# A change to a kernel

A Trainium2 kernel in Tile. Each change is traced through the code before it is run; then its result is given, and at the end why.

## The inputs

From the reference program:

~~~python
D_MODEL = 1024
BATCH = 1
SEQ = 1024
DEPTH = 2
GRID_W = 64
CTX_LEN = 256
FOURIER_W = D_MODEL // 4
FOURIER_GC = 64
FOURIER_GROUPS = FOURIER_W // FOURIER_GC
DIFF_HD = 64
DIFF_VD = 2 * DIFF_HD
DIFF_HEADS = (D_MODEL - FOURIER_W) // DIFF_VD
QK_W = DIFF_HEADS * 2 * DIFF_HD
V_W = DIFF_HEADS * DIFF_VD
EVEN_IN_W = FOURIER_W + 2 * QK_W + V_W
DIFF_SCALE = DIFF_HD ** -0.5
Q_BLOCK = 128
ROPE_BASE = 10000.0
ROPE_FREQS = DIFF_HD // 4
S5_W = D_MODEL // 2
S5_GC = 16
S5_GROUPS = S5_W // S5_GC
S5_STATE = 64
GMLP_W = D_MODEL // 2
GMLP_GC = 128
GMLP_GROUPS = GMLP_W // GMLP_GC
CHUNK = 128
ODD_IN_W = S5_W + 2 * GMLP_W
MIX_W = D_MODEL
FFN_W = 4 * D_MODEL
LN_EPS = 1e-5
ALPHA = (2 * DEPTH) ** 0.25
BETA = (8 * DEPTH) ** -0.25
N_EVEN = (DEPTH + 1) // 2
N_ODD = DEPTH // 2
kernel_name = 'hybrid_fourier_diffattn_s5_gmlp_diffusion_trunk'
_first_inputs = setup_inputs
_narrow_inputs = setup_inputs
~~~

The reference program's inputs, by name, type and shape:

~~~text
x: float32 [1, 1024, 1024]
c: float32 [1, 1024]
ctx: float32 [1, 256, 1024]
c_ctx: float32 [1024]
w_mod: float32 [2, 1024, 6144]
b_mod: float32 [2, 6144]
w_out: float32 [2, 1024, 1024]
b_out: float32 [2, 1024]
ln_mix_g: float32 [2, 1024]
ln_mix_b: float32 [2, 1024]
w_ffn1: float32 [2, 1024, 4096]
b_ffn1: float32 [2, 4096]
w_ffn2: float32 [2, 4096, 1024]
b_ffn2: float32 [2, 1024]
ln_ffn_g: float32 [2, 1024]
ln_ffn_b: float32 [2, 1024]
w_in_ab: float32 [1, 1024, 2560]
lam_q1: float32 [1, 64]
lam_k1: float32 [1, 64]
lam_q2: float32 [1, 64]
lam_k2: float32 [1, 64]
subln_g: float32 [1, 128]
w_in_cd: float32 [1, 1024, 1536]
s5_lam_re: float32 [1, 2, 32, 64]
s5_lam_im: float32 [1, 2, 32, 64]
s5_log_dt: float32 [1, 2, 32]
s5_b_re: float32 [1, 2, 32, 64, 16]
s5_b_im: float32 [1, 2, 32, 64, 16]
s5_c_re: float32 [1, 2, 32, 16, 64]
s5_c_im: float32 [1, 2, 32, 16, 64]
s5_d: float32 [1, 512]
w_glu: float32 [1, 512, 512]
b_glu: float32 [1, 512]
w_sp: float32 [1, 4, 128, 128]
b_sp: float32 [1, 4, 128]
~~~

## The kernel

This version passes the check below. Parts that the changes do not touch are left out, as marked.

~~~python
import math
from contextlib import ExitStack
from itertools import islice
import numpy as np
import concourse.bass as bass
import concourse.tile as tile
from concourse import mybir
import concourse._compat as _compat
def _warn_once_fixed(msg, *args, **kwargs):
    kwargs.pop("level", None)
_compat.warn_once_per_call_stack = _warn_once_fixed
_compat.log.warn_once_per_call_stack = _warn_once_fixed
# ... lines 13 to 20 left out
OP = mybir.AluOpType
# ... lines 22 to 25 left out
L = 1024
LC = 256
NT = 10
# ... lines 29 to 35 left out
def consts():
# ... lines 37 to 42 left out
    cf = np.stack([c, c], axis=2).reshape(L, 64)
    sf = np.stack([-s, s], axis=2).reshape(L, 64)
    rope = np.stack([cf, sf], axis=1).reshape(128, 8, 2, 64)
# ... lines 46 to 62 left out
class Prog:
    def __init__(self, tc, A, ctx, stop=None):
        self.tc, self.nc, self.A, self.ctx, self.stop = tc, tc.nc, A, ctx, stop
        self.nq = 0
    def pool(self, name, bufs=1, side=None, space=None, ctx=None):
        kw = dict(name=name, bufs=bufs)
        if side:
            kw["side"] = side
        if space is not None:
            kw["space"] = space
        if space is not DR:
            kw["reuse_waits"] = "tile"
        return (ctx or self.ctx).enter_context(self.tc.tile_pool(**kw))
    def dma(self, out, in_):
        return self.nc.sync.dma_start(out, in_)
    def behind(self):
        return self.tc.issue_after(self.last.ins)
    def mm3(self, out, ah, al, bh, bl, first=True, last=True):
        m = self.nc.tensor.matmul
        m(out, ah, bh, start=first, stop=False)
        m(out, ah, bl, start=False, stop=False)
        m(out, al, bh, start=False, stop=last)
    def hi(self, eng, out, in_):
        nc = self.nc
        if eng == "a":
            nc.scalar.activation(out, in_, AF.Copy)
        elif eng == "v":
            nc.vector.tensor_copy(out, in_)
        else:
            nc.gpsimd.tensor_scalar(out, in_, 1.0, 0.0, op0=OP.mult, op1=OP.add)
    def lo(self, eng, out, in_, hi):
        e = self.nc.vector if eng == "v" else self.nc.gpsimd
        e.tensor_tensor(out, in_, hi.bitcast(F32), op=OP.subtract)
    def split(self, hi, lo, in_, eh="a", el="v"):
        self.hi(eh, hi, in_)
        self.lo(el, lo, in_, hi)
    def rsqrt_(self, out, var, tmp):
        nc = self.nc
        nc.scalar.activation(tmp, var, AF.Sqrt, bias=self.eps)
# ... lines 102 to 111 left out
    def setup(self):
        nc, A = self.nc, self.A
        self.cst = self.pool("cst")
        self.dram = self.pool("dram", space=DR)
        c = self.cst
# ... lines 117 to 146 left out
    def mod_pe(self, l, c0, wp, pp):
        nc, A = self.nc, self.A
        ps = [pp.tile([128, 512], F32, name="mps", bufs=4) for _ in range(4)]
        for kt in range(8):
            w = wp.tile([128, 2048], F32, name="wm", bufs=3)
# ... lines 152 to 154 left out
            for b in range(4):
                nc.tensor.matmul(ps[b][:2], self.sil[:, kt], w[:, b * 512:(b + 1) * 512], start=kt == 0, stop=kt == 7)
        row = wp.tile([2, 2048], F32, name="mrow", bufs=1)
        for b in range(4):
            nc.scalar.activation(row[:, b * 512:(b + 1) * 512], ps[b][:2], AF.Copy)
# ... lines 160 to 165 left out
    def xn(self, pool, x, bufs=3):
        mv = self.ln_stats(pool, x)
        xn = pool.tile([128, 1024], F32, name="xn", bufs=bufs)
        self.nc.vector.tensor_scalar(xn, x, mv[:, 0:1], mv[:, 3:4], op0=OP.subtract, op1=OP.mult)
        return xn
    def p0(self):
        nc, A, tc = self.nc, self.A, self.tc
        self.hTc = ExitStack()
        hp = self.pool("hT", side="left", ctx=self.hTc)
        self.hTh = hp.tile([128, 8, TOK], F32R, name="hTh")
        self.hTl = hp.tile([128, 8, TOK], F32R, name="hTl")
        self.foc = ExitStack()
        fp = self.pool("fo", side="right", ctx=self.foc)
        with ExitStack() as c:
            p = self.pool("p0", side="right", ctx=c)
            pp = self.pool("p0p", space=PS, ctx=c)
            raw = {}
            wm = {}
            order = (0, 1, 2, 3, 4, 5, 6, 7, 8, 9)
            def load_x(j):
# ... lines 186 to 188 left out
                raw[j] = x
# ... lines 190 to 196 left out
            lp = p.tile([64, 2], F32, name="lp")
            le = p.tile([128, 2], F32, name="le")
            ps = [pp.tile([128, 512], F32, name="mps", bufs=4) for _ in range(4)]
            def mod_k(kt):
                for b in range(4):
                    nc.tensor.matmul(ps[b][:2], self.sil[:, kt], wm[kt, b // 2][:, b % 2 * 512:b % 2 * 512 + 512], start=kt == 0, stop=kt == 7)
# ... lines 203 to 257 left out
        nc, A = self.nc, self.A
# ... lines 259 to 272 left out
    def fourier(self):
        nc, A = self.nc, self.A
        with ExitStack() as c:
# ... lines 276 to 280 left out
            def channels(j):
                ps = pp.tile([128, 512], F32, name="zps", bufs=3)
# ... lines 283 to 294 left out
            def rows(a, P):
# ... lines 296 to 301 left out
                def mirror():
                    lo = 1 if a == 0 else 0
# ... lines 304 to 358 left out
            for a in range(2):
                ps = pp.tile([128, 256], F32, name="P", bufs=4)
# ... lines 361 to 370 left out
        w = self.WR[h, q] = self.aw.tile([128, 2, 384], F32, name="wr", bufs=2)
# ... lines 372 to 374 left out
    def split_w(self, h, q):
        wh = self.aw.tile([128, 2, 384], F32R, name="wh", bufs=4)
        wl = self.aw.tile([128, 2, 384], F32R, name="wl", bufs=4)
        self.W[h, q] = wh, wl
        self.split(wh, wl, self.WR[h, q], "a", WLO)
    def attention(self):
        nc, A = self.nc, self.A
        with ExitStack() as c:
# ... lines 383 to 386 left out
            sub = p.tile([128, 128], F32, name="sub")
# ... lines 388 to 396 left out
            def build_c(h):
                kh = p.tile([128, 2, LC], F32R, name="kch", bufs=2)
                kl = p.tile([128, 2, LC], F32R, name="kcl", bufs=2)
                K = KR[h].rearrange("p j c a d -> p j c (a d)")
# ... lines 401 to 406 left out
            def build_k(h, cc):
# ... lines 408 to 410 left out
                K = KR[h].rearrange("p j c a d -> p j c (a d)")
# ... lines 412 to 440 left out
            def score(s, cc):
# ... lines 442 to 445 left out
                if cc == 0:
                    s.B = pp.tile([128, 2, LC], F32, name="B", bufs=1)
# ... lines 448 to 496 left out
                s.on = p.tile([128, 128], F32, name="on", bufs=1)
# ... lines 498 to 519 left out
            def z_out(h, j, z):
# ... lines 521 to 529 left out
                cf = rope[:, j, None, 0].to_broadcast([128, 4, 64])
# ... lines 531 to 543 left out
            N = len(seq)
# ... lines 545 to 551 left out
            def part(n, h, i, o):
# ... lines 553 to 605 left out
        p, A = self.py, self.A
# ... lines 607 to 612 left out
        nc, A = self.nc, self.A
# ... lines 614 to 617 left out
            self.wo.append([p.tile([128, 4, 1024], F32R, name=f"wo{z}") for z in "hl"])
# ... lines 619 to 631 left out
    def mod_rows(self, l, p, pp, tag, bufs, j0=0, j1=48):
# ... lines 633 to 643 left out
    def small(self, p):
        return p.tile([128, 8], F32, name="sc", bufs=6)
    def rstd(self, o):
        self.nc.scalar.activation(o, o, AF.Sqrt, bias=self.eps, scale=1.0 / 1024)
        self.nc.vector.reciprocal(o, o)
    def add_res(self, t, src, res, sc, G=None, eng="v"):
# ... lines 650 to 655 left out
    def post(self, t, g, b, scr, sc, tmp=None):
        nc = self.nc
        V = nc.vector
        V.tensor_scalar(sc[:, 1:2], sc[:, 0:1], -1.0 / 1024, None, op0=OP.mult)
        nc.scalar.activation(scr, t, AF.Square, bias=sc[:, 1:2], accum_out=sc[:, 2:3])
# ... lines 661 to 669 left out
    def norm_stats(self, t, scr, sc):
        nc = self.nc
        V = nc.vector
        V.tensor_scalar(sc[:, 5:6], sc[:, 4:5], -1.0 / 1024, None, op0=OP.mult)
        nc.scalar.activation(scr, t, AF.Square, bias=sc[:, 5:6], accum_out=sc[:, 6:7])
# ... lines 675 to 682 left out
    def gate_rows(self, p, l, j0, s, bias, G=None, GB=None, by=1 / ALPHA):
        G = G if G is not None else p.tile([128, 1024], F32, name="G", bufs=1)
# ... lines 685 to 687 left out
        self.nc.gpsimd.tensor_tensor(GB, G, GB, op=OP.mult)
# ... lines 689 to 691 left out
    def h_group(self, p, pp, xns, oh, ol, vi, sc, sh, tag="tps", ef="v", el="v", th="hf"):
        nc = self.nc
        n = len(xns) * 128
        for kt in range(8):
# ... lines 696 to 709 left out
    def p2(self):
        nc, A = self.nc, self.A
        self.h2c, self.h2cc, self.pxc = ExitStack(), ExitStack(), ExitStack()
        hp = self.pool("h2x", side="right", ctx=self.h2c)
        self.h2 = {0: (hp.tile([128, 8, L], F32R, name="h2h"), hp.tile([128, 8, L], F32R, name="h2l"))}
        m = self.modT[0]
        cx, cp, co, ct = self.pxc, ExitStack(), ExitStack(), ExitStack()
        px = self.pool("p2x", side="right", ctx=cx)
        po = self.pool("p2o", side="right", space=PS, ctx=co)
        pp = self.pool("p2p", side="left", space=PS, ctx=cp)
# ... lines 720 to 745 left out
        def hg(a, pp=pp, tag="tps"):
# ... lines 747 to 755 left out
        def prod(j):
# ... lines 757 to 763 left out
            for kt in range(8):
                h, l = yt[j, kt // 4]
                wh, wl = self.wo[kt // 4]
                for n in range(2):
                    ns = slice(n * 512, (n + 1) * 512)
# ... lines 769 to 793 left out
        self.ffw = self.ff_weights(0)
        self.ffw[1](0, 0)
        self.accc = ExitStack()
        self.acc = self.pool("acc", side="left", ctx=self.accc).tile([128, NT, 1024], F32, name="acc")
# ... lines 798 to 804 left out
    def ff_psum(self, i):
        self.ffp = (self.ffp if i else ()) + (self.pool(f"ffp{i}", side="left", space=PS, ctx=self.ffc),)
    def ff_weights(self, l, G2=None):
        nc, A = self.nc, self.A
        w1v = A["w_ffn1"][l].rearrange("(k p) n -> p k n", p=128)
        cf, self.ffc = ExitStack(), ExitStack()
        p = self.pool("ffw", side="left", ctx=cf)
        W1, W2 = {}, {}
        def pair(k, q=None):
            return [(q or p).tile([128, 512], F32R, name=f"{k}{z}", bufs=4 if q else 3) for z in "hl"]
        def load(i, f, el="v", raw=None, to=None):
            for q in range(2):
                w = raw[q] if raw else p.tile([128, 4, 128], F32, name="w1r", tag="wr", bufs=4)
                if not raw:
                    self.dma(w, w1v[:, q * 4:q * 4 + 4, f * 128:(f + 1) * 128])
                W1[i, q] = pair("w1", to)
                self.split(*W1[i, q], w.rearrange("p k n -> p (k n)"), "a", el)
            for q in range(2):
                w = p.tile([128, 512], F32, name="w2r", tag="wr", bufs=4)
                d = self.dma(w, A["w_ffn2"][l, f * 128:(f + 1) * 128, q * 512:q * 512 + 512])
                if i == 0:
                    self.last = d
                if G2 is not None:
                    nc.gpsimd.tensor_tensor(w, w, G2[:, q * 512:q * 512 + 512], op=OP.mult)
                W2[i, q] = pair("w2", to)
                self.split(*W2[i, q], w, "a", el)
        return cf, load, W1, W2, p, pair
    def ffn(self, l, jobs, hook, preset=False, late=99, last=()):
        nc, A = self.nc, self.A
        acc = self.acc
        b1 = self.cst.tile([128, 32], F32, name=f"b1{l}")
        self.dma(b1, A["b1T"][l])
        ch = [(*self.h2[0], 0, 512, 0), (*self.h2[0], 512, 1024, 4)]
        ch.append((0, 0, 0, 256, 8))
        _, load, W1, W2, _, _ = self.ffw
        p = self.pool("ff", side="left", ctx=self.ffc)
        if l:
            self.ff_psum(0)
        self.ff_psum(1)
        pp, pq = self.ffp
        AH = {}
        N = len(jobs)
        fresh = set() if preset else set(range(NT))
        def ff1(i, c):
            f = (jobs[i][0] if i < N else last[i - N])
            hh, hl, s0, s1, t0 = ch[c] if c < 2 else (*self.h2[1], *ch[c][2:])
            n = s1 - s0
            ps = pp.tile([128, 512], F32, name="f1", bufs=2)
            for kt in range(8):
                wh, wl = (w[:, kt % 4 * 128:kt % 4 * 128 + 128] for w in W1[i, kt // 4])
                self.mm3(ps[:, :n], wh, wl, hh[:, kt, s0:s1], hl[:, kt, s0:s1], kt == 0, kt == 7)
                if n == 512:
                    hook(i, p, pp, kt)
            a = p.tile([128, 512], F32, name="a", bufs=2)
            nc.scalar.activation(a[:, :n], ps[:, :n], AF.Relu, bias=b1[:, f:f + 1])
            nc.gpsimd.tensor_tensor(a[:, :n], a[:, :n], a[:, :n], op=OP.mult)
            k = "" if n == 512 else "c"
            AH[i, c] = [p.tile([128, n], F32R, name=z + k, bufs=4 if n == 512 else 2) for z in ("ah", "al")]
            self.split(*AH[i, c], a[:, :n])
        def ff2(i, j, ks=None, ps=None):
            c = j // 4
            end = i == N
            ts = slice(j * 128 - ch[c][4] * 128, j * 128 - ch[c][4] * 128 + 128)
            ps = ps or [None, None]
            ks = ks or (range(N, N + len(last)) if end else (i,))
            for n in range(2):
                if ps[n] is None:
                    ps[n] = pq.tile([128, 512], F32, name="f2", bufs=5)
                for k in ks:
                    ah, al = AH[k, c]
                    self.mm3(ps[n], ah[:, ts], al[:, ts], *W2[k, n], not end or k == N, not end or k == N + len(last) - 1)
            if end and ks[-1] < N + len(last) - 1:
                return ps
            for n in range(2):
                ns = slice(n * 512, (n + 1) * 512)
                if j in fresh:
                    nc.scalar.activation(acc[:, j, ns], ps[n], AF.Copy)
                elif end:
                    if n == 0:
                        self.sc[j] = self.small(self.cst)
                    nc.vector.scalar_tensor_tensor(acc[:, j, ns], acc[:, j, ns], 1.0, ps[n], op0=OP.mult, op1=OP.add,
                                                   accum_out=self.sc[j][:, 5 * n:5 * n + 1])
                else:
                    nc.vector.tensor_tensor(acc[:, j, ns], acc[:, j, ns], ps[n], op=OP.add)
            fresh.discard(j)
        tiles = lambda i: [j for c in jobs[i][1] for j in range(ch[c][4], ch[c][4] + (ch[c][3] - ch[c][2]) // 128)]
        for i in range(N):
            if i + 1 < N:
                load(i + 1, jobs[i + 1][0], "v" if i + 1 < late else "p")
            todo = tiles(i - 1) if i else []
            cs = jobs[i][1]
            for k, c in enumerate(cs):
                ff1(i, c)
                hook(i, p, pp)
                for j in todo[len(todo) * k // len(cs):len(todo) * (k + 1) // len(cs)]:
                    ff2(i - 1, j)
                    hook(i, p, pp)
            if i == N - 1 and last:
                load(N, last[0])
        if last:
            hook(N, p, pp)
            todo = tiles(N - 1)
            for k in range(len(last)):
                if k + 1 < len(last):
                    load(N + k + 1, last[k + 1], to=self.lastp)
                ff1(N + k, 0)
                for j in todo[len(todo) * k // len(last):len(todo) * (k + 1) // len(last)]:
                    ff2(N - 1, j)
            ff1(N, 1)
            for j in range(4):
                ff2(N, j)
                hook(N + 1 + j, p, pp)
            for k in range(1, len(last)):
                ff1(N + k, 1)
            part = {j: ff2(N, j, range(N, N + len(last) - 1)) for j in LT}
            for j in range(4, 8):
                ff2(N, j, *((range(N + len(last) - 1, N + len(last)), part[j]) if j in part else ()))
                hook(N + 1 + j, p, pp)
            return p, pp, pq
        for j in tiles(N - 1):
# ... lines 925 to 930 stand in the diff
        def fin(b, ac):
            for _ in range(wait):
                yield
            z = pp.tile([128, 4, 2], F32, name=zt[0], bufs=zt[1])
            for j in range(4):
                for s_ in range(streams):
                    nc.tensor.matmul(z[:, j, s_:s_ + 1], ac[s_][:, j * 128:(j + 1) * 128], self.ones[:, 0:1], start=True, stop=True)
            js = slice(4 * b, 4 * b + 4)
            o = self.modT[l][:, js, 0:streams]
            nc.vector.tensor_tensor(o, z[:, :, 0:streams], self.bmod[:, l, js, None].to_broadcast([128, 4, streams]), op=OP.add)
            if b in (2, 3, 8, 9):
                nc.vector.tensor_scalar(o, o, 1.0, None, op0=OP.add)
        for b in blocks:
            ac = [p.tile([128, 512], F32, name="mac", tag=mt[0], bufs=mt[1]) for s_ in range(streams)]
            for kt in range(8):
                w = p.tile([128, 512], F32, name="wm", tag=wt[0], bufs=wt[1])
                self.dma(w, A["w_mod"][l, kt * 128:(kt + 1) * 128, b * 512:(b + 1) * 512])
                for s_ in range(streams):
# ... lines 949 to 953 left out
                    elif kt == 0:
# ... lines 955 to 957 left out
                next(last, None)
                yield
            last = fin(b, ac)
            if not wait:
                next(last, None)
                yield
        for _ in last:
            yield
    def ffn0(self):
        nc, A = self.nc, self.A
        m, m1, acc = self.modT[0], self.modT[1], self.acc
        K = KT0
        jobs = [(0, (0, 1)), (1, (0, 1, 2)), (0, (2,))] + [(f, (0, 1, 2)) for f in range(2, 32 - K)] + [(f, (2, 0)) for f in range(32 - K, 32)] + [(f, (1,)) for f in range(32 - K, 32)]
        iB = 33
        at = []
        x = 9
        for n, d, gap in PACE:
            x += gap
            for _ in range(n):
                at.append(int(x))
                x += d
        parts = {x: at.count(x) for x in at}
        st = dict(n=0, fl=None, fs=None, tail=None, hc=None)
        c0 = ExitStack()
        T = self
        def hcols(a):
            if a < 8:
                return self.cols(self.h2[0], a * 128)
            o = [lambda kt, t=t: t[:, kt].rearrange("k (t c) -> k c t", t=8) for t in self.h2[1]]
            return (*o, lambda z: z.rearrange("k (c t) -> k c t", t=8))
        def hg(a, tag, ef, el, pp):
            s = int(a >= 8)
            return self.h_group(st["p0"], pp, [acc[:, a], acc[:, a + 1]], *hcols(a), m1[:, 8:16, s], m1[:, 0:8, s], tag, ef, el)
        def rows(s):
            p = st["p0"]
            st["G"] = p.tile([128, 1024], F32, name="G", bufs=1)
            self.mod_row(st["G"], 0, 40, s)
        def post(j, eng):
# ... lines 996 to 998 left out
            t = acc[:, j]
            sc = self.small(self.cst)
# ... lines 1001 to 1006 left out
        def tail_a(pp):
            p = st["p0"] = self.pool("t0", side="right", ctx=c0)
# ... lines 1009 to 1013 left out
        def hook(i, p, pp, mid=None):
            if mid is not None:
# ... lines 1016 to 1021 left out
            if i == 1 and not st["hc"]:
                self.pxc.close()
                hp = self.pool("h2c", side="right", ctx=self.h2cc)
                self.h2[1] = (hp.tile([128, 8, LC], F32R, name="h2ch"), hp.tile([128, 8, LC], F32R, name="h2cl"))
                st["hc"] = self.h_group(p, pp, [acc[:, 8], acc[:, 9]], *self.cols(self.h2[1], 0), m[:, 32:40, 1], m[:, 24:32, 1], "ms", th="a")
# ... lines 1027 to 1030 left out
            if i == 0:
                for _ in self.h2l:
# ... lines 1033 to 1035 left out
            if st["fl"] is None and 0 < i < iB:
                st["fs"] = ExitStack()
                q = self.pool("fs", side="left", ctx=st["fs"])
                def fill():
                    yield from self.s5_setup(q, pp)
                    yield from self.mod_v(1, range(4), 2, q, pp, ("s5k", 3), ("q", 6), ("ms", 1), eng=ME)
                    yield from self.mod_v(1, range(4, MF), 1, q, pp, ("s5k", 3), ("q", 6), ("ms", 1), eng=ME2)
                st["fl"] = fill()
            if i < iB:
                for _ in range(parts.get(n, 0)):
# ... lines 1046 to 1081 left out
            ws[kt] = pair("w1" if tag == "w" else "w2") if tag != "a" else [p.tile([128, 512], F32R, name=z, bufs=4) for z in ("ah", "al")]
            self.split(*ws[kt], w)
        p, pp, pq = self.ffn(0, jobs, hook, late=LATE)
        for kt, tag in ((5, "w"), (6, "x"), (7, "x")):
            ws_load(kt, p, tag)
        hq = st["tail"]["hg"]
        for _ in hq:
# ... lines 1089 to 1091 left out
            z = pq.tile([128, 512], F32, name="f2", bufs=5)
# ... lines 1093 to 1121 left out
        for _ in hq:
# ... lines 1123 to 1127 left out
        for _ in hq:
# ... lines 1129 to 1137 left out
        for kt in range(NPRE):
# ... lines 1139 to 1147 left out
    def mixer1(self):
        nc, A = self.nc, self.A
        V, G = nc.vector, nc.gpsimd
        acc, m1 = self.acc, self.modT[1]
        hh, hl = self.h2[0]
# ... lines 1153 to 1178 left out
        pp = self.pool("mp", space=PS, ctx=cp)
# ... lines 1180 to 1183 left out
                w = (p or pw).tile([128, 512], F32, name="wr", bufs=4 if p else 2)
# ... lines 1185 to 1187 left out
            h = pw.tile([128, 512], F32R, name="wh", bufs=10)
            l = pw.tile([128, 512], F32R, name="wl", bufs=10)
# ... lines 1190 to 1248 left out
        def half_out(j, W, res, px):
# ... lines 1250 to 1258 left out
            for n in range(2):
# ... lines 1260 to 1264 left out
                ns = slice(n * 512, n * 512 + 512)
# ... lines 1266 to 1326 left out
        def load(g):
            if g >= 32:
                return
            wt = p.tile([128, 2, 3, 64], F32, name="wt", bufs=2)
            self.dma(wt, self.wst[:, :, g].rearrange("r p x c -> p r x c"))
            tb = p.tile([128, 2, 2, 160], F32, name="tb", bufs=2)
            for hf in range(2):
                self.dma(tb[hf * 64:hf * 64 + 64], self.tabd[:, g].rearrange("(r p) x s -> p r x s", r=2))
            ot = p.tile([128, 2, 2, 128], F32, name="ot", bufs=3)
            self.dma(ot, self.od[:, :, g].rearrange("r p x n -> p r x n"))
            mt = p.tile([128, 128], F32, name="mt", bufs=3)
            self.dma(mt, self.md[:, g])
            T[g] = [wt, tb, ot, mt]
# ... lines 1340 to 1392 left out
        for g in range(32):
# ... lines 1394 to 1399 left out
            load(g + 2)
# ... lines 1401 to 1405 left out
        for _ in fl:
            pass
        M(99)
        cs.close()
        cy2.close()
        res = self.acc
        pg = self.pool("gl", side="right", ctx=self.gc)
        gx = pg.tile([128, 8, L], F32R, name="gx")
        hl = pg.tile([128, 8, L], F32R, name="h3")
        cg = ExitStack()
        gT = self.pool("gT", side="right", ctx=cg).tile([128, 4, L], F32, name="gT")
        cw = ExitStack()
        p = self.pool("wg", side="left", ctx=cw)
# ... lines 1419 to 1422 left out
        for k in range(4):
            w = pw.tile([128, 512], F32, name="wr", bufs=2)
            self.dma(w, A["w_glu"][0, k * 128:(k + 1) * 128])
            self.split(wg[0][:, k], wg[1][:, k], w)
        for hf in range(2):
            for k in range(4):
# ... lines 1429 to 1431 left out
                s = slice(hf * 512, hf * 512 + 512)
# ... lines 1433 to 1435 left out
                self.lo("v", gx[:, 4 + k, s], gT[:, k, s], gx[:, k, s])
        WO = {}
        kn = iter([(k, n) for k in range(4) for n in range(2)])
        for hf in range(2):
            s = slice(hf * 512, hf * 512 + 512)
            for m in range(4):
                z = pp.tile([128, 512], F32, name="z", bufs=3)
                ms = slice(m * 128, m * 128 + 128)
                for k in range(4):
                    self.mm3(z, wg[0][:, k, ms], wg[1][:, k, ms], gx[:, k, s], gx[:, 4 + k, s], k == 0, k == 3)
# ... lines 1446 to 1449 left out
                nc.scalar.activation(sg, z, AF.Sigmoid, bias=bg[:, m:m + 1])
                V.tensor_tensor(gT[:, m, s], gT[:, m, s], sg, op=OP.mult)
        M(99)
        cw.close()
        cp.close()
        cc.close()
        self.h2 = {0: (hl, gx)}
        m = m1
        c2, cy, cq = ExitStack(), ExitStack(), ExitStack()
        p = self.pool("q2", side="right", ctx=c2)
        py = self.pool("qy", side="right", ctx=cy)
        pp = self.pool("q2p", space=PS, ctx=cq)
# ... lines 1462 to 1465 left out
        G2 = self.Gr
        GB2 = p.tile([128, 1024], F32, name="GB2")
        xn, sc = {}, {}
        def split(j):
            yh = py.tile([128, 4, 128], F32R, name="yth", bufs=2)
            yl = py.tile([128, 4, 128], F32R, name="ytl", bufs=2)
            js = slice(j * 128, j * 128 + 128)
            nc.scalar.activation(yh, gT[:, :, js], AF.Copy)
            self.lo("p", yl, gT[:, :, js], yh)
            return yh, yl
# ... lines 1476 to 1482 left out
        def hg(a, pp, tag):
            return self.h_group(p, pp, [xn[a], xn[a + 1]], *self.cols((hl, gx), a * 128), m[:, 32:40, 0], m[:, 24:32, 0], tag)
        hq = iter(())
        yt = split(0)
        for j in range(8):
            nx = split(j + 1) if j < 7 else None
            o = pp.tile([128, 1024], F32, name="o", bufs=2)
            for k in range(4):
                for n in range(2):
                    self.mm3(o[:, n * 512:n * 512 + 512], yt[0][:, k], yt[1][:, k], *WO[k, n], k == 0, k == 3)
                    next(hq, None)
            yt = nx
            sc[j] = self.small(self.cst)
            self.add_res(res[:, j], o, res[:, j], sc[j])
            if j == 0:
                self.gate_rows(p, 1, 40, 0, A["b_ffn2"][1], G2, GB2, 1)
            if j < 4:
                post(j)
            if j in (4, 6):
                hq = hg(j - 4, pp, "tps")
        raw = [py.tile([128, 4, 128], F32, name="w1r", tag="yt" + z, bufs=2) for z in "hl"]
        for q in range(2):
            self.dma(raw[q], A["w_ffn1"][1].rearrange("(k p) n -> p k n", p=128)[:, q * 4:q * 4 + 4, 0:128])
        for _ in hq:
            pass
        cq.close()
# ... lines 1509 to 1515 stand in the diff
        def fin(j, k, parts=1):
            p = st["p"]
            t = res[:, j]
            s = self.sc[j]
            scr = p.tile([128, 1024], F32, name="scr", bufs=2)
            V.tensor_scalar(s[:, 0:1], s[:, 0:1], s[:, 5:6], None, op0=OP.add)
            V.tensor_scalar(s[:, 1:2], s[:, 0:1], -1.0 / 1024, None, op0=OP.mult)
            nc.scalar.activation(scr, t, AF.Square, bias=s[:, 1:2], accum_out=s[:, 2:3])
            self.rstd(s[:, 2:3])
            out = A["out"].rearrange("o (p j) d -> (o p) j d", j=8)[:, j]
            c = 1024 - k
            if k:
                a = slice(c, 1024)
                V.tensor_scalar(s[:, 3:4], s[:, 1:2], s[:, 2:3], None, op0=OP.mult)
                nc.scalar.activation(t[:, a], t[:, a], AF.Identity, bias=s[:, 3:4], scale=s[:, 2:3])
# ... lines 1531 to 1536 left out
        def hook(i, p, pp, mid=None):
            if mid not in (None, 1, 5):
                return
            if i in (2, 4) and i != st["h"]:
                st["h"] = i
                for _ in st["hq"]:
                    pass
                st["hq"] = hg(i + 2, pp, "ms")
            new = mid is None and i != st["i"]
            st["k"] = 0 if new else st["k"] + (mid is None)
            if i < K1 and (mid or st["k"] in HK):
                next(st["hq"], None)
            if mid:
                return
            st["i"] = i
            if new:
                for j in {0: (4, 5), 1: (6, 7)}.get(i, ()):
                    post(j)
                if i == K1:
# ... lines 1556 to 1565 stand in the diff
                    st["b"] = q.tile([128, 1024], F32, name="lb")
# ... lines 1567 to 1577 stand in the diff
        self.gc.close()
    def s5_setup(self, p, pp):
        nc, A = self.nc, self.A
        V, G = nc.vector, nc.gpsimd
        MAG = 12582912.0
        P = p.tile([128, 24, 32], F32, name="s5p")
        SL = dict(raw=(0, 3), dt=(3, 1), t1=(4, 1), t2=(5, 1), t3=(6, 1), k=(7, 1), ab=(8, 2), em=(10, 2), ex=(12, 2), t4=(14, 2), k2=(16, 2),
                  be=(18, 1), rh=(19, 1), rl=(20, 1), Fr=(21, 1), Fi=(22, 1), x=(8, 1), x2=(9, 1), sh=(14, 1), chh=(15, 1),
                  sn=(16, 1), cm=(17, 1), Th=(18, 1), Tl=(23, 1), nFi=(3, 1))
        def S(name, n=1):
            i, n = SL[name]
            return P[:, i] if n == 1 else P[:, i:i + n]
        def ts(o, a, s1, o1, s2=None, o2=None):
            if s2 is None:
                V.tensor_scalar(o, a, s1, None, op0=o1)
            else:
                V.tensor_scalar(o, a, s1, s2, op0=o1, op1=o2)
        def stt(o, a, s_, b, o1, o2):
            V.scalar_tensor_tensor(o, a, s_, b, op0=o1, op1=o2)
        tt = lambda o, a, b, op: V.tensor_tensor(o, a, b, op=op)
        M, AD, SU = OP.mult, OP.add, OP.subtract
        def rnd(o, a, grid=MAG):
            ts(o, a, grid, AD)
            ts(o, o, grid, SU)
        def expm1(x, em, two, ki, t, k, n):
            ts(x, x, -90.0, OP.max, 89.0, OP.min)
            ts(k, x, 1.4426950408889634, M)
            rnd(k, k)
            ts(k, k, -127.0, OP.max)
            stt(x, k, -0.693359375, x, M, AD)
            stt(x, k, 2.12194440e-4, x, M, AD)
            ts(t, x, 1.0 / 5040, M)
            for c in (720, 120, 24, 6, 2, 1):
                stt(t, t, 1.0 / c, x, AD, M)
            ts(k, k, 127.0, AD, 8388608.0, M)
            V.tensor_copy(ki, k)
            V.tensor_copy(two, ki.bitcast(F32))
            tt(t, t, two, M)
            ts(k, two, 1.0, SU)
            tt(em, t, k, AD)
            tt(two, t, two, AD)
        I = p.tile([128, 64], I32, name="s5i")
        q = lambda n: p.tile([128, n], F32, name="s5q", tag="q", bufs=6)
        raw = S("raw", 3)
        self.dma(raw, A["s5p"])
        re, im, dt = raw[:, 0], raw[:, 1], S("dt")
        t1, t2, t3 = S("t1"), S("t2"), S("t3")
        V.tensor_copy(t1, raw[:, 2])
        expm1(t1, t2, dt, I[:, 0:32], t3, S("k"), 32)
        yield
        ab, em, ex = S("ab", 2), S("em", 2), S("ex", 2)
        tt(ab[:, 0], re, dt, M)
        ts(ab[:, 1], ab[:, 0], 8.0, M)
        fl = lambda a: a.rearrange("p a b -> p (a b)")
        expm1(fl(ab), fl(em), fl(ex), I, fl(S("t4", 2)), fl(S("k2", 2)), 64)
        be, k, rh, rl = S("be"), S("k"), S("rh"), S("rl")
        tt(be, im, dt, M)
        ts(k, be, 1.0 / (2 * math.pi), M)
        rnd(k, k)
        stt(t1, k, -6.28125, be, M, AD)
        C2 = 2029.0 / 1048576
        ts(t2, k, C2, M)
        tt(rh, t1, t2, SU)
        tt(t1, t1, rh, SU)
        tt(t1, t1, t2, SU)
        stt(rl, k, -(2 * math.pi - 6.28125 - C2), t1, M, AD)
        yield
        x, x2, sh, chh = S("x"), S("x2"), S("sh"), S("chh")
        tt(x, rh, rl, AD)
        ts(x, x, 0.5, M)
        tt(x2, x, x, M)
        ts(sh, x2, 1.0 / math.factorial(13), M)
# ... lines 1650 to 1652 left out
        ts(chh, x2, -1.0 / math.factorial(14), M)
        for n in (12, 10, 8, 6, 4, 2):
            stt(chh, chh, (-1.0) ** (n // 2) / math.factorial(n), x2, AD, M)
        ts(chh, chh, 1.0, AD)
# ... lines 1657 to 1659 left out
        tt(sn, sh, chh, M)
        ts(sn, sn, 2.0, M)
        tt(cm, sh, sh, M)
        ts(cm, cm, -2.0, M)
        ts(t1, cm, 1.0, AD)
        tt(PW[:, 0, 1], ex[:, 0], t1, M)
        tt(PW[:, 1, 1], ex[:, 0], sn, M)
        tt(t2, em[:, 0], t1, M)
        tt(t2, t2, cm, AD)
        Fr, Fi = S("Fr"), S("Fi")
        li = PW[:, 1, 1]
        tt(t1, re, re, M)
        tt(t3, im, im, M)
        tt(t1, t1, t3, AD)
        V.reciprocal(t1, t1)
        tt(Fr, t2, re, M)
        tt(t3, li, im, M)
        tt(Fr, Fr, t3, AD)
        tt(Fr, Fr, t1, M)
        tt(Fi, li, re, M)
        tt(t3, t2, im, M)
        tt(Fi, Fi, t3, SU)
        tt(Fi, Fi, t1, M)
        yield
        Th, Tl = S("Th"), S("Tl")
        K = 8 / (2 * math.pi)
        Kh = 163.0 / 128
        rnd(t1, rh, 1.5 * 2 ** 12)
        tt(t2, rh, t1, SU)
        tt(t2, t2, rl, AD)
        ts(t2, t2, K, M)
        stt(t2, t1, K - Kh, t2, M, AD)
        ts(t1, t1, Kh, M)
        rnd(t3, t1)
        tt(t1, t1, t3, SU)
# ... lines 1695 to 1720 left out
        ps = pp.tile([128, 4, 128], F32, name="ms", bufs=1)
# ... lines 1722 to 1733 left out
        NP = q(576).rearrange("p (x e g) -> p x e g", x=2, e=9)
# ... lines 1735 to 1795 left out
        for gq in range(8):
            gs = slice(gq * 4, gq * 4 + 4)
            pr = []
            for r in range(2):
                c2 = p.tile([128, 2, 4, 16], F32, name="s5c", bufs=1)
                for hf in range(2):
                    self.dma(c2[hf * 64:hf * 64 + 64], A["s5cP"][:, :, r, gs])
                bx = p.tile([128, 2, 4, 16], F32, name="s5b", bufs=1)
                self.dma(bx, A["s5bP"][:, :, r, gs])
                bu = p.tile([128, 2, 4, 16], F32, name="s5bu", bufs=1)
                bb = p.tile([128, 4, 16], F32, name="s5bb", bufs=1)
                fb = lambda z: z[:, r, gs, None].to_broadcast([128, 4, 16])
# ... lines 1808 to 1819 left out
                self.dma(self.od[r, :, gs, 0], n4(o1)[:, :, 1 - r:9 - r].rearrange("p g e i -> p g (e i)"))
# ... lines 1821 to 1824 left out
                self.dma(self.od[r, :, gs, 1], n4(o2).rearrange("p g e i -> p g (e i)"))
                yield
                ps = pp.tile([16, 4, 8, 16], F32, name="ms", bufs=1)
                for g in range(4):
                    nc.tensor.matmul(ps[:, g].rearrange("p e i -> p (e i)"), bb[:, g], n4(o1)[:, g, r:8 + r].rearrange("p e i -> p (e i)"),
                                     start=True, stop=True)
                if r == 0:
                    rr = q(512).rearrange("p (g e i) -> p g e i", g=4, e=8)[0:16]
                    nc.scalar.activation(rr, ps, AF.Copy)
                else:
                    rv = q(512).rearrange("p (g e i) -> p g e i", g=4, e=8)[0:16]
                    nc.scalar.activation(rv, ps, AF.Copy)
                    self.dma(self.rrd[gs, :, 0:7].rearrange("g i e k -> i g (e k)"), rv[:, :, 0:7].rearrange("i g e k -> i g (e k)"))
# ... lines 1838 to 1842 left out
                    self.dma(self.rrd[gs, :, 7:15].rearrange("g i e k -> i g (e k)"), rr.rearrange("i g e k -> i g (e k)"))
                    for t in range(8):
                        self.dma(self.md[t * 16:t * 16 + 16, gs], self.rrd[gs, :, 7 - t:15 - t].rearrange("g i e k -> i g (e k)"))
                yield
ORD = ("S0 U2+ T0 w0 d M0 l2 U0 w1 T1 U1 X0 V0 l3 k0 T2 U2 k1 X1 a V1 t V2 1 q P d+ 3 C S0+ Q T0+",
       "w2 w3 2 M0 1 U0 1 V0 P t 1 S1- 2 X0 Q 1 q 1 X1 3 C",
       "S0 T0 S1 U0 m 1 M0 T1 V0 1 M1 U1 T2 T1- U2 V1 m d 1 d+ X0 V2 t q 1 V1- X1 2 C P Q 1 S0+ 1",
       "T0 U0 S1 T1 1 V0 U1 T2 V1 l0 M0 l1 U2 M1 X0 m 1 c 2 V2 1 X1 S1+ t q 1 C 1 P Q 1",
       "S0 T0 U0 M0 d T1 U1 X1 V0 T2 U2 V1 V2 X0 P C t q Q k0 k1 S0+ a T0+ d+ t+",
       "U0 q V0 d+ W M0 X0 P X1 W C Q W",
       "S0 t T0 M0 S1 M1 q U0 d+ W T1 U1 V0 X0 V1 T1- X1 T2 C S0+ M0+ U2 V2 P Q",
       "T0 U0 S1 T1 M1 U1 T2 X0 V0 X1 V1 U2 C V2 P Q T0+",
       "U0 T1 V0 U1 T2 V1 U2 V2 P Q")
ORDERED = {mybir.EngineType.DVE, mybir.EngineType.Activation, mybir.EngineType.Pool}
NH = 6
MODS = 2
WLO = "v"
KT0 = 8
# ... lines 1861 to 1868 stand in the diff
XB = 3
PE_ = 'pvvp'
HM = (1, 5)
HN = (0, 1, 3)
LATE = 37
MF = 4
ME = 'pp'
ME2 = 'p'
WOP = (2, 2, 1, 1, 1, 1, 0, 0)
WOE = 'p'
MQ = 1
MB = 11
MP = (3,) * 14 + (2,) * 9 + (0,) * 5 + (2,) * 4
SPO = {(7, 0): 0, (7, 1): 1, (7, 2): 2, (7, 3): 3}
# ... lines 1883 to 1885 left out
def build(tc, A, stop=None):
    with ExitStack() as ctx:
# ... lines 1888 to 1891 left out
        if stop == "s5set":
            with ExitStack() as c:
                p = P.pool("ff", side="left", ctx=c)
                pp = P.pool("ffp", space=PS, ctx=c)
                for _ in P.s5_setup(p, pp):
# ... lines 1897 to 1906 left out
        P.atc.close()
        if stop == "attn":
            A["dbg"]["yd"] = P.yd
            P.pyc.close()
            P.woc.close()
            return P
        P.p2()
        if stop == "p2":
            A["dbg"]["x1d"] = P.x1d
            hd = P.dram.tile([128, 8, TOK], F32, name="hd")
            tc.nc.sync.dma_start(hd[:, :, 0:L], P.h2[0][0].bitcast(F32))
            tc.nc.sync.dma_start(hd[:, :, L:TOK], P.h2[1][0].bitcast(F32))
            A["dbg"]["hd"] = hd
            P.h2cc.close()
            P.h2c.close()
            return P
        P.ffn0()
        if stop == "ffn0":
            A["dbg"]["x2d"] = P.x2d
            P.accc.close()
            P.ffw[0].close()
            P.h2c.close()
# ... lines 1929 to 1933 left out
def arrange(inputs):
    f = lambda a: np.ascontiguousarray(a)
    I = {k: np.asarray(v) for k, v in inputs.items()}
    out = consts()
    for k in ("x", "ctx", "w_mod", "w_in_ab", "w_out", "b_out", "ln_mix_g", "ln_mix_b", "w_ffn1", "w_ffn2", "b_ffn2", "ln_ffn_g", "ln_ffn_b", "w_in_cd", "w_glu"):
# ... lines 1939 to 1941 left out
    out["b1T"] = f(I["b_ffn1"].reshape(2, 32, 128).transpose(0, 2, 1))
# ... lines 1943 to 1963 left out
    arrays, A = {}, {}
    for name, a in arrange(inputs).items():
        arrays[f"in_{name}_dram"] = a
        A[name] = nc.dram_tensor(f"in_{name}_dram", a.shape, mybir.dt.from_np(a.dtype), kind="ExternalInput").ap()
# ... lines 1968 to 1972 left out
~~~

## The check

Each version is built for the chip and then run in the instruction-level simulator with its race detector on. The run must end, and the outputs must be finite and agree with the reference within bounds. A version can fail by a data race, a semaphore race, a deadlock, NaN or inf, wrong values, a read of memory that it has not written, or a refusal by the build. The simulator fills memory that was never written with NaN and refuses most reads of bytes that still belong to an earlier tile. Tile gives a tile its slot at its first write; tiles of one tag take their slots in the order in which the code first writes them, while other ready work may be reordered; a deadlock over slots is found when the kernel is built. The race detector takes semaphore waits and drains, with what follows from them, as order. Queue order serves between TensorE's matmuls and transposes, except in the row-tile case below; on another engine it does not order a compute instruction's write after an earlier compute instruction's read, whatever the distance. It also counts as data races, when nothing orders them, two engines on one PSUM bank and 32-partition quadrant, reads included; two matmuls from different row tiles of one tiling mode into one bank and quadrant; and two Pool instructions in which different Q7 cores both read or both write the same 16 partitions, the cores being counted from each operand's start partition. A wait on an engine's compute instruction covers its earlier compute instructions. Most reads of SBUF or PSUM bytes last written under another tensor's name are refused, padding included.

## Change 1, to the kernel above

~~~diff
--- before.py
+++ after.py
@@ -925,6 +925,203 @@
             ff2(N - 1, j)
             hook(N, p, pp)
         return p, pp, pq
+    def ffs_weights(self, l, G2=None):
+        nc, A = self.nc, self.A
+        w1v = A["w_ffn1"][l].rearrange("(k p) n -> p k n", p=128)
+        cf, self.ffc = ExitStack(), ExitStack()
+        p = self.pool("ffw", side="left", ctx=cf)
+        W1, W2 = {}, {}
+        def unit(tag="wr", bufs=4, p=p):
+            return p.tile([128, 512], F32, name=tag, bufs=bufs)
+        def parts(u, tag, el):
+            h, l = (p.tile([128, 512], F32R, name=tag + z, bufs=WB) for z in "hl")
+            self.split(h, l, u, "a", el)
+            return h, l
+        def load1(i, f, raw=None):
+            for q in range(2):
+                if raw:
+                    W1[i, q] = parts(raw[q].rearrange("p k n -> p (k n)"), "w1", LO1[q])
+                    continue
+                u = unit()
+                self.dma(u.rearrange("p (k n) -> p k n", k=4), w1v[:, q * 4:q * 4 + 4, f * 128:(f + 1) * 128])
+                W1[i, q] = parts(u, "w1", LO1[q])
+        def raw2(f, q, u):
+            self.dma(u, A["w_ffn2"][l, f * 128:(f + 1) * 128, q * 512:q * 512 + 512])
+            if G2 is not None:
+                nc.gpsimd.tensor_tensor(u, u, G2[:, q * 512:q * 512 + 512], op=OP.mult)
+            return u
+        def load2(i, f):
+            for q in range(2):
+                W2[i, q] = parts(raw2(f, q, unit()), "w2", "v")
+        def load_pair(i, fs):
+            pool = self.pairs
+            b11, b12, b21, b22 = (raw2(f, q, unit("w2", PB, pool)) for f in fs for q in range(2))
+            sub = lambda o, a, b, e: (nc.gpsimd if e == "p" else nc.vector).tensor_tensor(o, a, b, op=OP.subtract)
+            t1, t2, t4 = (unit("w2", PB, pool) for _ in range(3))
+            sub(t1, b12, b11, SUB2[0])
+            sub(b12, b22, b12, SUB2[1])
+            sub(t2, b22, t1, SUB2[2])
+            sub(t4, b21, t2, SUB2[3])
+            for m, u in ((1, b11), (6, t2), (7, b12), (4, t4), (5, t1), (3, b22), (2, b21)):
+                W2[i, -m] = lambda u=u, m=m: parts(u, "w2", LO2[m])
+        return cf, load1, load2, load_pair, W1, W2
+    def ffs(self, l, jobs, hook, last):
+        nc, A = self.nc, self.A
+        acc = self.acc
+        b1 = self.cst.tile([128, 32], F32, name=f"b1{l}")
+        self.dma(b1, A["b1T"][l])
+        hh, hl = self.h2[0]
+        _, load1, load2, load_pair, W1, W2 = self.ffw
+        p = self.pool("ff", side="left", ctx=self.ffc)
+        self.ff_psum(0)
+        self.ff_psum(1)
+        pp, pq = self.ffp
+        AU, AH = {}, {}
+        N = len(jobs)
+        isp = lambda i: i < N and isinstance(jobs[i][0], tuple)
+        def lo_of(u, el):
+            h, lo = (p.tile([128, 512], F32R, name="a" + z, bufs=4) for z in "hl")
+            self.split(h, lo, u, "a", el)
+            return h, lo
+        def ff1(i, c, k=0, whole=False):
+            f = jobs[i][0] if i < N else last[i - N]
+            f = f[k] if isinstance(f, tuple) else f
+            w = (i, k) if isp(i) else i
+            ps = pp.tile([128, 512], F32, name="f1", bufs=2)
+            for kt in range(8):
+                wh, wl = (w_[:, kt % 4 * 128:kt % 4 * 128 + 128] for w_ in W1[w, kt // 4])
+                self.mm3(ps, wh, wl, hh[:, kt, c * 512:c * 512 + 512], hl[:, kt, c * 512:c * 512 + 512], kt == 0, kt == 7)
+                hook(i, p, pp, kt)
+            a = (self.pairs if isp(i) else p).tile([128, 512], F32, name="a", bufs=PB if isp(i) else 2)
+            nc.scalar.activation(a, ps, AF.Relu, bias=b1[:, f:f + 1])
+            nc.gpsimd.tensor_tensor(a, a, a, op=OP.mult)
+            if isp(i):
+                AU[i, c, k] = a
+            else:
+                AH[i, c] = lo_of(a, "v")
+        def left(i):
+            a11, a21, a12, a22 = (AU[i, c, k] for k in range(2) for c in range(2))
+            s1, s2, s4 = (self.pairs.tile([128, 512], F32, name="a", bufs=PB) for _ in range(3))
+            tt = lambda o, a, b, op, e: (nc.gpsimd if e == "p" else nc.vector).tensor_tensor(o, a, b, op=op)
+            tt(s1, a21, a22, OP.add, SUB1[0])
+            tt(s2, s1, a11, OP.subtract, SUB1[1])
+            tt(a21, a11, a21, OP.subtract, SUB1[2])
+            tt(s4, a12, s2, OP.subtract, SUB1[3])
+            for m, u in ((1, a11), (6, s2), (7, a21), (4, a22), (5, s1), (3, s4), (2, a12)):
+                AH[i, -m] = lambda u=u, m=m: lo_of(u, "v")
+        G = {}
+        CH = {1: ("A", 1, 0, 0), 6: ("A", 0, 0, 1), 7: ("A", 0, 4, 1), 4: ("A", 0, 4, 0), 5: ("B", 1, 4, 1), 3: ("B", 0, 0, 1), 2: ("C", 1, 0, 0)}
+        def product(i, m):
+            bank, new, t0, n = CH[m]
+            for t in (AH, W2):
+                if callable(t[i, -m]):
+                    t[i, -m] = t[i, -m]()
+            (ah, al), (wh, wl) = AH[i, -m], W2[i, -m]
+            ns = slice(n * 512, n * 512 + 512)
+            for j in range(4):
+                if new:
+                    G[bank, j] = pq.tile([128, 512], F32, name="f2", bufs=5)
+                g = G[bank, j]
+                ts = slice(j * 128, j * 128 + 128)
+                self.mm3(g, ah[:, ts], al[:, ts], wh, wl, bool(new), True)
+                nc.vector.tensor_tensor(acc[:, t0 + j, ns], acc[:, t0 + j, ns], g, op=OP.add)
+        def ahead(i, ms):
+            for m in ms:
+                for t in (AH, W2):
+                    if callable(t[i, -m]):
+                        t[i, -m] = t[i, -m]()
+        def ff2(i, j, ks=None, ps=None):
+            c = j // 4
+            end = i == N
+            ts = slice(j % 4 * 128, j % 4 * 128 + 128)
+            ps = ps or [None, None]
+            ks = ks or (range(N, N + len(last)) if end else (i,))
+            for n in range(2):
+                if ps[n] is None:
+                    ps[n] = pq.tile([128, 512], F32, name="f2", bufs=5)
+                for k in ks:
+                    ah, al = AH[k, c]
+                    self.mm3(ps[n], ah[:, ts], al[:, ts], *W2[k, n], not end or k == N, not end or k == N + len(last) - 1)
+            if end and ks[-1] < N + len(last) - 1:
+                return ps
+            for n in range(2):
+                ns = slice(n * 512, (n + 1) * 512)
+                if end:
+                    if n == 0:
+                        self.sc[j] = self.small(self.cst)
+                    nc.vector.scalar_tensor_tensor(acc[:, j, ns], acc[:, j, ns], 1.0, ps[n], op0=OP.mult, op1=OP.add,
+                                                   accum_out=self.sc[j][:, 5 * n:5 * n + 1])
+                else:
+                    nc.vector.tensor_tensor(acc[:, j, ns], acc[:, j, ns], ps[n], op=OP.add)
+        def load(i, part=None):
+            if i >= N:
+                load1(i, last[i - N])
+                load2(i, last[i - N])
+            elif isp(i):
+                if part in (None, 0):
+                    load1((i, 0), jobs[i][0][0])
+                if part in (None, 1):
+                    load1((i, 1), jobs[i][0][1])
+                    load_pair(i, jobs[i][0])
+            else:
+                if i:
+                    load1(i, jobs[i][0])
+                load2(i, jobs[i][0])
+        def first(i):
+            if isp(i):
+                return [(0, 0), (1, 0), (1, 1), (0, 1)]
+            return [(c, 0) for c in jobs[i][1]]
+        def second(i, n):
+            if i < 0:
+                return [[] for _ in range(n + 1)]
+            if isp(i):
+                g = {4: ((1,), (6,), (7,), (4, 5), (3, 2)), 3: ((1,), (6,), (7,), (4, 5, 3, 2)), 2: ((1,), (6, 7), (4, 5, 3, 2))}[n]
+                return [[lambda m=m: product(i, m) for m in x] for x in g]
+            t = [j for c in jobs[i][1] for j in range(4 * c, 4 * c + 4)]
+            return [[]] + [[lambda j=j: ff2(i, j) for j in t[len(t) * k // n:len(t) * (k + 1) // n]] for k in range(n)]
+        load(0)
+        for i in range(N):
+            fs = first(i)
+            gs = second(i - 1, len(fs))
+            if i + 1 < N:
+                load(i + 1, 0)
+            for g in gs[0]:
+                g()
+            for k, (c, b) in enumerate(fs):
+                ff1(i, c, b)
+                hook(i, p, pp)
+                if isp(i) and k == len(fs) - 1:
+                    left(i)
+                if k == max(0, len(fs) // 2 - 1) and i + 1 < N and isp(i + 1):
+                    load(i + 1, 1)
+                for g in gs[k + 1]:
+                    g()
+                    hook(i, p, pp)
+            if isp(i):
+                ahead(i, (1, 6))
+            if i == N - 1:
+                load(N)
+        hook(N, p, pp)
+        gs = second(N - 1, len(last))
+        for g in gs[0]:
+            g()
+        for k in range(len(last)):
+            if k + 1 < len(last):
+                load(N + k + 1)
+            ff1(N + k, 0)
+            for g in gs[k + 1]:
+                g()
+        self.prc.close()
+        ff1(N, 1)
+        for j in range(4):
+            ff2(N, j)
+            hook(N + 1 + j, p, pp)
+        for k in range(1, len(last)):
+            ff1(N + k, 1)
+        part = {j: ff2(N, j, range(N, N + len(last) - 1)) for j in LT}
+        for j in range(4, 8):
+            ff2(N, j, *((range(N + len(last) - 1, N + len(last)), part[j]) if j in part else ()))
+            hook(N + 1 + j, p, pp)
     def mod_v(self, l, blocks, streams, p, pp, wt, mt, zt, wait=4, eng="vv"):
         nc, A = self.nc, self.A
         last = iter(())
@@ -1509,7 +1706,7 @@
         self.wc.close()
         K1, K2 = KT1
         A_, B_, F_ = (0,), (1,), (0, 1)
-        jobs = [(f, A_) for f in range(K1)] + [(f, B_) for f in range(K1)] + [(f, F_) for f in range(K1, 32 - K2)]
+        jobs = [(f, A_) for f in range(K1)] + [(f, B_) for f in range(K1)] + [(f, F_) for f in range(K1, 32 - K2 - NP * 2)] + [((f, f + 1), F_) for f in range(32 - K2 - NP * 2, 32 - K2, 2)]
         N = len(jobs)
         st = dict(i=-1, h=-1, k=0, hq=iter(()))
         ct = ExitStack()
@@ -1556,10 +1753,10 @@
                     for _ in st["hq"]:
                         pass
                     c2.close()
-                if i == N - 1:
                     cg.close()
-                    self.lastp = self.pool("wl", side="right", ctx=ct)
-                if i == N:
+                    self.prc = ExitStack()
+                    self.pairs = self.pool("ffx", side="right", ctx=self.prc)
+                if i == N + 1:
                     q = st["p"] = self.pool("t1", side="right", ctx=ct)
                     st["g"] = q.tile([128, 1024], F32, name="lg")
                     self.row(st["g"], A["ln_ffn_g"][1])
@@ -1567,11 +1764,11 @@
                     self.row(st["b"], A["ln_ffn_b"][1])
             if i > N:
                 fin(i - N - 1, FIN[i - N - 1])
-        self.ffw = self.ff_weights(1, G2)
+        self.ffw = self.ffs_weights(1, G2)
         self.ffw[1](0, jobs[0][0], raw=raw)
         cy.close()
         self.sc = {}
-        self.ffn(1, jobs, hook, True, last=tuple(range(32 - K2, 32)))
+        self.ffs(1, jobs, hook, tuple(range(32 - K2, 32)))
         self.ffc.close()
         self.ffw[0].close()
         ct.close()
@@ -1861,8 +2058,14 @@
 EV = ({2: 8, 5: 9, 9: 0, 12: 1, 16: 2, 20: 3}, {18: 8, 26: 0, 34: 2})
 PACE1 = (4, 3, 3) * 9 + (1,) * 5
 PACE = ((7, 4, 0), (24, 5, 0), (33, 3, 12), (35, 2.7, 0))
-KT1 = (6, 3)
+KT1 = (6, 2)
 LT = (4, 5)
+NP = 12
+WB, PB = 3, 10
+LO1 = "vp"
+LO2 = {m: "v" for m in range(1, 8)}
+SUB1 = "pppp"
+SUB2 = "pppp"
 F0 = 3
 NPRE = 4
 ZE = 'papvap'
~~~

### Trace

1. Hunks in order.
   - New `ffs_weights`: pool `ffw` (left), tags `wr` x4 and `w1h/w1l/w2h/w2l` with `bufs=WB`. `load_pair` uses tag `w2` in `self.pairs`.
   - New `ffs`: pool `ff` with `a` x2 and `ah/al` x4; PSUM tags `f1` x2 and `f2` x5. It adds `left`, `product`, `ahead` and a tail over `last`.
   - `jobs`: the last jobs become pairs `(f, f + 1)`.
   - `hook`: `cg.close()` moves to `i == K1`, `ffx` opens there, `self.lastp` is gone, and `t1` opens at `N + 1`.
   - The calls switch to `ffs_weights` and `ffs`.
   - Constants: `KT1 = (6, 2)`, `NP = 12`, `WB, PB = 3, 10`.

2. Jobs. K1 = 6, K2 = 2. Six A jobs, six B jobs, then `range(6, 32 - 2 - 24)` = `range(6, 6)`, which is empty, then 12 pairs (6,7) to (28,29). N = 24, pairs are i = 12..23, and `last` = (30, 31). Every f from 0 to 31 is covered for both halves.

3. Is the seven-product algebra right? `a11, a21, a12, a22` come from k outer, c inner, so the first digit is the token half. `s1 = a21+a22`, `s2 = s1-a11`, `a21 = a11-a21`, `s4 = a12-s2`. On the right, `t1 = b12-b11`, `b12 = b22-b12`, `t2 = b22-t1`, `t4 = b21-t2`.
   - Bank A holds P1, added to tiles 0-3 n=0; then P1+P6 to tiles 0-3 n=1; then +P7 to tiles 4-7 n=1; then +P4 to tiles 4-7 n=0.
   - Bank B holds P5, added to tiles 4-7 n=1; then P5+P3 to tiles 0-3 n=1.
   - Bank C holds P2, added to tiles 0-3 n=0.
   - The four sums equal the block product, with the sign of P4 right because `t4` is `b21 - t2`.

4. Does `mm3(g, ..., bool(new), True)` keep accumulating after a `stop`? The Trainium skill's PSUM page says `last_mm` has no observable effect, and that a synchronised read within a group is allowed. With `start=False` the bits set by P1 stay set, so P6 adds. No other group shares the bank, since each `f2` tile is one full 2 KiB bank. This closes.

5. `f2` slots in the pairs: A takes 4. B,0 takes the fifth, and B,1 waits for A,0, whose last use is product 4, issued before product 5. C follows B's last use in the same way. This closes.

6. Pools. `hook(6)` closes `c2`, then `cg`, then opens `ffx`; its first use is `load(12, 1)` at i = 11, later. `prc.close()` comes after gs[2] of the tail, where the last of `(1,), (6, 7), (4, 5, 3, 2)` has been turned into tiles. `t1` opens at `hook(N + 1)`. Right-side nesting is LIFO. `ffx` is 20 x 2 KiB = 40 KiB and is gone before `t1`; before, `wl` (16 x 2 KiB = 32 KiB) stood together with `t1`'s two rows and two `scr` (16 KiB). Space closes.

7. Tag `a` in `ffx`, 10 slots: at `left(i)` alive are four `AU`, three sums and units 3 and 2 of pair i-1, so 9. This closes.

8. Tag `w2` in `ffx`, 10 slots: at i = 12, k = 1, `load_pair(13)` wants 7 while pair 12 holds 7. b11, b12 and b21 take the free three, and b22 takes the slot freed by unit 1 in `ahead(12)`. `sub(t1...)` on Pool then waits for unit 6, whose `ahead` step also splits `s2`, which `left(12)` makes on Pool later in the code. Is that a cycle? Only if Pool is held to code order. `ORDERED` names Pool, but its use is left out. In `ffn0`, `load(i + 1)` already puts an Activation copy for a fourth `w1h` tile before the Relu that a third `ff1` needs, with 3 slots and 2 `f1` banks, and that version builds. So ready work passes a blocked instruction, `left(12)` can run, and this is no certain failure.

9. The tail: which pool holds the weights of jobs N and N+1? The old code passed `to=self.lastp`, with `bufs=4 if q else 3`, so later `last` slices lived in their own pool. In the new code `load(i)` for `i >= N` calls `load2`, hence `parts(raw2(f, q, unit()), "w2", "v")`, and `parts` always does `p.tile([128, 512], F32R, name=tag + z, bufs=WB)` in `ffw`. Tag `w2h` therefore has 3 slots for everything.

10. First writes of `w2h` from the end of i = 23, in code order:
    - `ahead(23, (1, 6))`: m1, m6.
    - `load(N)`: W2[24,0], W2[24,1].
    - the tail's k = 0, `load(N + 1)`: W2[25,0], W2[25,1].
    - gs[1], gs[2]: m7, m4, m5, m3, m2.

    Slots by hand: m1, m6 and W2[24,0] fill the three. Product 1 (gs[0]) frees m1, which W2[24,1] takes. Product 6 frees m6, which W2[25,0] takes. W2[25,1] then needs a slot held by W2[24,0], W2[24,1] or W2[25,0].

11. Can one of those be released first? They are read only by `ff2(N, j)`, through `*W2[k, n]` with `ks = range(N, N + 2)`, for j = 0..7. W2[24,0] and W2[25,0] are last read at j = 7, n = 0, and W2[24,1] at j = 7, n = 1. Four tiles are needed over j = 0..7 and three slots exist.

12. Could reordering run all n = 0 groups first? `f2` tiles are first written in the order j0n0, j0n1, j1n0, and so on, with 5 banks. Each of j0n1..j3n1 takes a bank, starts with W2[24,1] and waits for W2[25,1], so four banks are stuck. The fifth passes j0n0..j4n0 through and then holds j4n1. j5n0 never gets a bank, so j = 7 is never reached and no `w2h` slot is freed. Products 7, 4, 5, 3 and 2 of pair 23 are also behind W2[25,1] in the tag's order. The wait is circular whatever the engine order; `w2l` does the same.

13. `w1h` in the tail also wants four tiles (W1[24,0..1], W1[25,0..1]) with 3 slots. `ff1(N + 1, 0)` would stop at kt = 4 until `ff1(N, 1)`, which has a second `f1` bank, frees one. This one could resolve by reordering; the W2 cycle cannot.

14. Weighing: algebra, banks and pool nesting hold. Step 8 is possible only under strict Pool order. Steps 10 to 12 give a slot cycle on every schedule, which slot allocation meets when the kernel is built. The forecast is a deadlock over the `w2h` slots.

Verdict before the run: it deadlocks (chance of passing: 4 in 100).

### Result

The version deadlocked.

~~~text
DeadlockException: Deadlock detected!
Tile w1h_28234 (needed by I-28236, InstActivation from kernel.py::88) is waiting for a slot of tag 'w1h' (without tag= or offset=, a tile's tag is its name) of pool 'ffw' (bufs=3); all of that tag's slots are held by w1h_28182, w1h_28188, w1h_28228.
Tile w2h_28248 (needed by I-28250, InstActivation from kernel.py::88) is waiting for a slot of tag 'w2h' (without tag= or offset=, a tile's tag is its name) of pool 'ffw' (bufs=3); all of that tag's slots are held by w2h_28195, w2h_28202, w2h_28241.
If the tiles on a line above must be live at the same time, raise bufs= for their tag or give some of them another tag.
  line 2172, in kernel: with tile.TileContext(nc, schedule_with_timeline_sim=True) as tc:
~~~

## Trying a fix

Steps 9 to 13 found it. `w2h_28195`, `w2h_28202` and `w2h_28241` are W2[24,0], W2[24,1] and W2[25,0]; `w2h_28248` is W2[25,1]. On the `w1h` line, `w1h_28182`, `w1h_28188` and `w1h_28228` are W1[24,0], W1[24,1] and W1[25,0]; `w1h_28234` is W1[25,1].

~~~diff
--- before.py
+++ after.py
@@ -934,9 +934,9 @@
         def unit(tag="wr", bufs=4, p=p):
             return p.tile([128, 512], F32, name=tag, bufs=bufs)
-        def parts(u, tag, el):
-            h, l = (p.tile([128, 512], F32R, name=tag + z, bufs=WB) for z in "hl")
+        def parts(u, tag, el, to=None):
+            h, l = ((to or p).tile([128, 512], F32R, name=tag + z, bufs=2 if to else WB) for z in "hl")
             self.split(h, l, u, "a", el)
             return h, l
-        def load1(i, f, raw=None):
+        def load1(i, f, raw=None, to=None):
             for q in range(2):
                 if raw:
@@ -945,5 +945,5 @@
                 u = unit()
                 self.dma(u.rearrange("p (k n) -> p k n", k=4), w1v[:, q * 4:q * 4 + 4, f * 128:(f + 1) * 128])
-                W1[i, q] = parts(u, "w1", LO1[q])
+                W1[i, q] = parts(u, "w1", LO1[q], to)
         def raw2(f, q, u):
             self.dma(u, A["w_ffn2"][l, f * 128:(f + 1) * 128, q * 512:q * 512 + 512])
@@ -951,7 +951,7 @@
                 nc.gpsimd.tensor_tensor(u, u, G2[:, q * 512:q * 512 + 512], op=OP.mult)
             return u
-        def load2(i, f):
+        def load2(i, f, to=None):
             for q in range(2):
-                W2[i, q] = parts(raw2(f, q, unit()), "w2", "v")
+                W2[i, q] = parts(raw2(f, q, unit()), "w2", "v", to)
         def load_pair(i, fs):
             pool = self.pairs
@@ -1054,8 +1054,8 @@
                 else:
                     nc.vector.tensor_tensor(acc[:, j, ns], acc[:, j, ns], ps[n], op=OP.add)
-        def load(i, part=None):
+        def load(i, part=None, to=None):
             if i >= N:
-                load1(i, last[i - N])
-                load2(i, last[i - N])
+                load1(i, last[i - N], to=to)
+                load2(i, last[i - N], to=to)
             elif isp(i):
                 if part in (None, 0):
@@ -1103,15 +1103,16 @@
                 load(N)
         hook(N, p, pp)
-        gs = second(N - 1, len(last))
+        gs = second(N - 1, 2)
         for g in gs[0]:
             g()
-        for k in range(len(last)):
-            if k + 1 < len(last):
-                load(N + k + 1)
-            ff1(N + k, 0)
-            for g in gs[k + 1]:
+        for c in range(2):
+            ff1(N, c)
+            for g in gs[c + 1]:
                 g()
         self.prc.close()
-        ff1(N, 1)
+        self.lastp = self.pool("wl", side="right", ctx=self.gc)
+        for k in range(1, len(last)):
+            load(N + k, to=self.lastp)
+            ff1(N + k, 0)
         for j in range(4):
             ff2(N, j)
~~~

Job 25 gets two slots per weight tag in `wl`, opened once `ffx` is gone. In `ffw`, job 24 keeps two `w2h` slots and products 7, 4, 5, 3 and 2 share the third in turn. `ah` holds two tail tiles beside two for products. `wl` takes 16 KiB beside about 16 KiB of `t1`, under the old 48. Numerical bounds of the seven products, and races the deadlock may have hidden, remain the main risks. Chance of passing: 77 in 100.

The patched version stopped with an error in the simulator.

~~~text
RuntimeError: I-24521: start=False matmul into f2_24473 outside an open accumulation group in that PSUM bank (none started, already stopped, or the data belongs to another group): missing start=True?
~~~

### A second try, on top of the first

The first try's cause held and that fault is gone: the version builds and runs. The deadlock hid another, where step 4 went wrong. The message refuses a `start=False` matmul into `f2_24473` for want of an open group. In `product`, `mm3(g, ah[:, ts], al[:, ts], wh, wl, bool(new), True)` closes a group at each product. By `CH`, products 6, 7 and 4 then go on in bank A and product 3 in bank B with `new` 0, so the first of their matmuls follows a stop. The Trainium skill's PSUM page gives `last_mm` no effect on the chip, but the check wants the group open. A stop only at products 4, 3 and 2 would leave VectorE reading open groups. Giving each product its own bank and group, and adding it to each block that needs it, avoids both and keeps the seven products.

~~~diff
--- before.py
+++ after.py
@@ -1010,20 +1010,17 @@
             for m, u in ((1, a11), (6, s2), (7, a21), (4, a22), (5, s1), (3, s4), (2, a12)):
                 AH[i, -m] = lambda u=u, m=m: lo_of(u, "v")
-        G = {}
-        CH = {1: ("A", 1, 0, 0), 6: ("A", 0, 0, 1), 7: ("A", 0, 4, 1), 4: ("A", 0, 4, 0), 5: ("B", 1, 4, 1), 3: ("B", 0, 0, 1), 2: ("C", 1, 0, 0)}
+        CH = {1: ((0, 0), (0, 1), (4, 1), (4, 0)), 6: ((0, 1), (4, 1), (4, 0)), 7: ((4, 1), (4, 0)), 4: ((4, 0),), 5: ((4, 1), (0, 1)), 3: ((0, 1),), 2: ((0, 0),)}
         def product(i, m):
-            bank, new, t0, n = CH[m]
             for t in (AH, W2):
                 if callable(t[i, -m]):
                     t[i, -m] = t[i, -m]()
             (ah, al), (wh, wl) = AH[i, -m], W2[i, -m]
-            ns = slice(n * 512, n * 512 + 512)
             for j in range(4):
-                if new:
-                    G[bank, j] = pq.tile([128, 512], F32, name="f2", bufs=5)
-                g = G[bank, j]
+                g = pq.tile([128, 512], F32, name="f2", bufs=5)
                 ts = slice(j * 128, j * 128 + 128)
-                self.mm3(g, ah[:, ts], al[:, ts], wh, wl, bool(new), True)
-                nc.vector.tensor_tensor(acc[:, t0 + j, ns], acc[:, t0 + j, ns], g, op=OP.add)
+                self.mm3(g, ah[:, ts], al[:, ts], wh, wl)
+                for t0, n in CH[m]:
+                    ns = slice(n * 512, n * 512 + 512)
+                    nc.vector.tensor_tensor(acc[:, t0 + j, ns], acc[:, t0 + j, ns], g, op=OP.add)
         def ahead(i, ms):
             for m in ms:
~~~

Every product now starts and stops one group before VectorE reads it. The blocks still receive 1+2, 1+6+5+3, 1+6+7+5 and 1+6+7+4. Each `f2` bank is free after at most four adds, so five slots suffice, and no SBUF is added. VectorE does 56 adds a pair, not 28, which can shift the schedule. The tail has not yet been simulated, and the rounding of the seven products against the bounds is the main doubt. Chance of passing: 82 in 100.

The patched version passed the check.

The run confirms the patched version for the check; it was not run on a chip. The patch removes both refusals, but gives up accumulation across products, and it places job 25's load after all of pair 23's products in the code, where change 1 had placed it after product 1 alone. The second part meets the check's rule: by the Trainium skill's PSUM page, a stop does not keep later matmuls from accumulating on the chip. That page also allows a synchronised read within a group, and no run shows whether the check would have refused a stop only at products 4, 3 and 2. "starts and stops one group" is false: `product` uses four, one for each j. `bufs=2` in `parts` must grow if `last` grows past two jobs; `second(N - 1, 2)` goes with the two token halves of `for c in range(2)` and does not depend on `last`.

## Why change 1 failed

The slot rule is in the first message: a tile waits while every slot of its tag is held. Before the change, `to=self.lastp` with `bufs=4 if q else 3` kept the later tail weights out of `ffw`.

Before the change, `ff2` ended each group with its last matmul, and no matmul added to that bank after the stop.

On a chip. The build stops while the instructions are being ordered, so no program exists and nothing reaches a chip.

The trace in hindsight. Steps 9 to 11 decided the deadlock, and step 12's conclusion stands. Step 11 gives `ks = range(N, N + 2)` for every j, but `LT` splits it into two calls for j = 4 and 5; the last readers stay the same. Step 12's "The fifth passes j0n0..j4n0 through" is false: product 5 of pair 23 writes its `f2` tile before `ff2(N, 0)` does and waits behind `W2[25, 1]`, so not even j0n0 gets a bank.

Step 13's "This one could resolve by reordering" is contradicted for this schedule: the message lists `w1h` as stuck too. The message does not say what kept `ff1(N, 1)` back, and the use of `ORDERED` is left out.

Step 8's doubt is settled. The stuck tiles are in the tail, and the patched version keeps `load_pair` and its ten slots and builds.

Step 4's "This closes" was wrong for the check: the first try's run refused a `start=False` matmul after a stop. Step 14's "algebra, banks and pool nesting hold" falls with it on the banks. The deadlock had hidden this. The patched version's agreement with the reference bears out step 3's block sums, though not the accumulation across products within a bank.

To carry over. When a change merges a tail's private weight pool into the main one, count per tag the tiles that stay live until the tail's last accumulation, in first-write order, against `bufs`. Also check that the last reader of a held tile does not stand behind the load that waits for its slot.
